# A change to a kernel

A Trainium2 kernel in raw Bass. Each change is traced through the code before it is run; then its result is given, and at the end why.

## The inputs

From the reference program:

~~~python
D_MODEL = 1024
BATCH = 1
SEQ = 256
DEPTH = 2
DEC_BATCH = 8
DEC_SEQ = 8
PAST_LEN = 2048
PAGE_SIZE = 128
D_MIX = 2 * D_MODEL
HG_WIDTH = D_MIX // 2
HG_KDIM = 128
HG_HEADS = HG_WIDTH // HG_KDIM
HG_VDIM = HG_WIDTH // HG_HEADS
HG_CHUNK = 32
LB_FLOOR = 1e-30
M_DINNER = D_MIX - HG_WIDTH
M_HEADDIM = 64
M_HEADS = M_DINNER // M_HEADDIM
M_DSTATE = 128
M_GROUPS = 2
CONV_W = 4
CONV_DIM = M_DINNER + 2 * M_GROUPS * M_DSTATE
M_CHUNK = 64
DT_MIN = 0.001
DT_MAX = 0.1
D_FF = 2816
EPS = 1e-6
PROJ_SIZES = (HG_HEADS * HG_KDIM, HG_HEADS * HG_KDIM, HG_HEADS * HG_VDIM, HG_HEADS * HG_VDIM, M_DINNER, CONV_DIM, M_HEADS)
D_PROJ = sum(PROJ_SIZES)
PROJ_SPLITS = tuple(int(s) for s in np.cumsum(PROJ_SIZES)[:-1])
kernel_name = "hymba_hgrn2_mamba2_macaron_step"
_drawn_inputs = setup_inputs
def setup_inputs(seed: int = 0) -> dict:
    key = jax.random.key(seed)
    ks = jax.random.split(key, 24)
    f32 = jnp.float32
    def nrm(k, shape, fan):
        return jax.random.normal(k, shape, f32) * (fan ** -0.5)
    def gauss(k, shape, s=1.0):
        return jax.random.normal(k, shape, f32) * s
    dt = jnp.exp(jax.random.uniform(ks[9], (DEPTH, M_HEADS), f32) * (math.log(DT_MAX) - math.log(DT_MIN)) + math.log(DT_MIN))
    return {
        "x_prompt": gauss(ks[0], (BATCH, SEQ, D_MODEL)),
        "x_sample": gauss(ks[1], (DEC_BATCH, DEC_SEQ, D_MODEL)),
        "state_hgrn": gauss(ks[2], (DEPTH, DEC_BATCH, HG_HEADS, HG_KDIM, HG_VDIM), 0.5),
        "state_ssm": gauss(ks[3], (DEPTH, DEC_BATCH, M_HEADS, M_HEADDIM, M_DSTATE), 0.5),
        "state_conv": gauss(ks[4], (DEPTH, DEC_BATCH, CONV_W - 1, CONV_DIM)),
        "w_in": nrm(ks[5], (DEPTH, D_MODEL, D_PROJ), D_MODEL),
        "hg_lb_logits": gauss(ks[6], (DEPTH, HG_HEADS * HG_KDIM)),
        "conv_w": nrm(ks[7], (DEPTH, CONV_W, CONV_DIM), CONV_W),
        "conv_b": gauss(ks[8], (DEPTH, CONV_DIM), 0.02),
        "dt_bias": dt + jnp.log(-jnp.expm1(-dt)),
        "a_log": jnp.log(jax.random.uniform(ks[10], (DEPTH, M_HEADS), f32, minval=1.0, maxval=16.0)),
        "d_skip": 1.0 + gauss(ks[11], (DEPTH, M_HEADS), 0.1),
        "hg_norm_w": 1.0 + gauss(ks[12], (DEPTH, HG_WIDTH), 0.05),
        "ssm_norm_w": 1.0 + gauss(ks[13], (DEPTH, M_DINNER), 0.05),
        "w_out": nrm(ks[14], (DEPTH, D_MIX, D_MODEL), D_MIX),
        "ffn1_w_gate": nrm(ks[15], (DEPTH, D_MODEL, D_FF), D_MODEL),
        "ffn1_w_up": nrm(ks[16], (DEPTH, D_MODEL, D_FF), D_MODEL),
        "ffn1_w_down": nrm(ks[17], (DEPTH, D_FF, D_MODEL), D_FF),
        "ffn2_w_gate": nrm(ks[18], (DEPTH, D_MODEL, D_FF), D_MODEL),
        "ffn2_w_up": nrm(ks[19], (DEPTH, D_MODEL, D_FF), D_MODEL),
        "ffn2_w_down": nrm(ks[20], (DEPTH, D_FF, D_MODEL), D_FF),
        "norm_gain": 1.0 + gauss(ks[21], (DEPTH, 6, D_MODEL), 0.05),
    }
def setup_inputs(seed=0):
    import zlib
    import numpy as np
    out = dict(_drawn_inputs(seed))
    spreads = {}
    factors = {}
    for name, (base, spread) in spreads.items():
        noise = np.random.default_rng([zlib.crc32(name.encode()), seed]).standard_normal(out[name].shape)
        drawn = base * np.exp(spread * noise) if base else spread * noise
        out[name] = __import__('jax').numpy.asarray(drawn.astype(out[name].dtype))
    for name, factor in factors.items():
        out[name] = (out[name] * factor).astype(out[name].dtype)
    return out
~~~

## The kernel

This version passes the check below. Parts that the changes do not touch are left out, as marked.

~~~python
from contextlib import ExitStack
import concourse.bass as bass
from concourse import mybir
F32 = mybir.dt.float32
F32R = mybir.dt.float32r
I32 = mybir.dt.int32
U8 = mybir.dt.uint8
ACT = mybir.ActivationFunctionType
ALU = mybir.AluOpType
ds = bass.ds
P = 128
LAYERS = 2
D = 1024
DT_ = D // P
SEQ = 256
NB, SL = 8, 8
NS = NB * SL
T = SEQ + NS
FF = 2816
FT = FF // P
KD = 128
HH_ = 8
HG = 4
MH, HD = 16, 64
PAIRS = MH // 2
CT = 12
# ... lines 27 to 36 left out
UNIT = 2048
U_UP1 = 0
U_DOWN1 = U_UP1 + FT
U_IN = U_DOWN1 + FT // 2
U_OUT = U_IN + 26
# ... lines 42 to 49 left out
STRIPS = (*(tuple((j, 32 * j, 32) for j in range(4)) for _ in range(6)), ((0, 32, 32), (2, 96, 32)), ((0, 64, 64), (1, 64, 64)))
C_GAIN, C_HGN, C_SSN, C_CB, C_CW, C_LBF, C_OML, C_DSK, C_DTB, C_A, C_END = (
    0, 48, 56, 64, 76, 124, 132, 140, 148, 164, 180)
NROW_A = 84
PROWC_AT = 128
TILES = ((0, 128), (128, 128), (256, 64))
TURNS = (0, 2, 1)
# ... lines 57 to 62 stand in the diff
    def __init__(self, ctx, nc, name, per_layer, before=0):
        self.sem = ctx.enter_context(nc.semaphore(name))
        self.per_layer, self.before = per_layer, before
    def after(self, l, n):
        return l * self.per_layer + (n + self.before)
# ... lines 68 to 70 left out
def build(nc, a, o, ctx):
# ... lines 72 to 80 left out
    at = base
    X, at = place("X", [P, DT_, T], F32, at)
    at_xh = at
    XH, at = place("XH", [P, DT_, T], F32R, at)
    at_xl = at
    XL, at = place("XL", [P, DT_, T], F32R, at)
    at_hh = at
    HH, at = place("HH", [P, FT, T], F32R, at)
    at_hl = at
    HL, at = place("HL", [P, FT, T], F32R, at)
    RAW, at = place("RAW", [P, 2, UNIT], F32, at)
    WH, at = place("WH", [P, 2, UNIT], F32R, at)
    WL, at = place("WL", [P, 2, UNIT], F32R, at)
    IDENT, at = place("IDENT", [P, P], F32, at)
    ONES, at = place("ONES", [P, P], F32, at)
    TRI, at = place("TRI", [P, P], F32, at)
    USTR, at = place("USTR", [P, P], F32, at)
    TRI8, at = place("TRI8", [NS, NS], F32, at)
    USTR8, at = place("USTR8", [NS, NS], F32, at)
    TRI8P, at = place("TRI8P", [NS, P], F32, at)
    MASK, at = place("MASK", [P, 8, P], U8, at)
    BLK4, at = place("BLK4", [NS, NB // 2], F32, at)
    SEL, at = place("SEL", [P, HG, P], F32, at)
    PALL, at = place("PALL", [P, LAYERS, C_END], F32, at)
    PAR, at = place("PAR", [P, C_END], F32, at)
    EPST, at = place("EPST", [P, 1], F32, at)
    FREE, at = place("FREE", [P, 1], F32, at)
    FREEV, at = place("FREEV", [P, 1], F32, at)
    at_cumt = at
    CUMT, at = place("CUMT", [32 + MH, T], F32, at)
    DTR, _ = place("DTR", [P, T], F32, at_cumt)
    RINV, at = place("RINV", [P, T], F32, at)
    WDT, at = place("WDT", [P, DT_, 32], F32, at)
    DSEL, at = place("DSEL", [P, MH], F32, at)
    DTT, at = place("DTT", [P, 3, MH], F32, at)
    DTW, at = place("DTW", [P, 5, 3, MH], F32, at)
    AT, at = place("AT", [P, 3, MH], F32, at)
    REM, at = place("REM", [P, 4, MH], F32, at)
    CUMS, at = place("CUMS", [P, 3, MH], F32, at)
    arena = at
    XROW, e = place("XROW", [P, 3, D], F32, arena)
# ... lines 122 to 133 left out
    MS, e = place("MS", [P, DT_, T], F32, arena)
    SQ, e = place("SQ", [P, DT_, T], F32, e)
# ... lines 136 to 140 left out
    YROW, _ = place("YROW", [P, 3, D], F32, at_sg)
# ... lines 142 to 153 left out
    SQO, _ = place("SQO", [P, HG, T], F32, at_w)
    FS, _ = place("FS", [P, HG, T], F32, at_w)
    RTO, _ = place("RTO", [P, T], F32, at_w + HG * T * 4)
    QM, _ = place("QM", [P, 2, HG, P], F32, e)
# ... lines 158 to 184 left out
    Z, _ = place("Z", [P, PAIRS, T], F32, at_hl + 8 * T * 4)
# ... lines 186 to 192 left out
    CS, _ = place("CS", [P, CT, 27], F32, at_ktok)
# ... lines 194 to 206 left out
    ST, _ = place("ST", [P, 2, 2, 2, P], F32, ebt)
# ... lines 208 to 216 left out
    SQS, _ = place("SQS", [P, PAIRS, T], F32, at_xb)
    PS = ctx.enter_context(nc.psum_tensor("PS", [P, 8, 512], F32))
# ... lines 219 to 222 left out
    def sig(name, per_layer=0, before=0):
        return Signal(ctx, nc, name, per_layer, before)
    consts_done = sig("consts_done")
    iota_done = sig("iota_done")
# ... lines 227 to 233 stand in the diff
    lb_exp = sig("lb_exp")
    const_step = sig("const_step")
    raw_landed = (sig("raw_landed0", 16 * UNITS // 2), sig("raw_landed1", 16 * UNITS // 2))
    hi_ready = sig("hi_ready", UNITS)
# ... lines 238 to 255 stand in the diff
    h_ready = sig("h_ready", FT, 2)
    hh_ready = sig("hh_ready", FT)
    hl_ready = sig("hl_ready", FT)
# ... lines 259 to 300 left out
    ah_ready = sig("ah_ready", 8)
    al_ready = sig("al_ready", 8)
# ... lines 303 to 366 left out
    def unit(u0, i=None, step=2):
        if i is None:
            return u0 % 2, u0, u0 // 2
        return u0 % 2, i * step + u0, i * (step // 2) + u0 // 2
    @block.sync
# ... lines 372 to 378 stand in the diff
            src = w[ds(l, 1), :, ds(c0, 256)].rearrange("o (k p) c -> p (o k) c", p=P)
            sp.dma_start(RAW[:, slot, :].rearrange("p (k c) -> p k c", c=256), src).then_inc(raw_landed[slot].sem, 16)
        def fetch_rows(l, w, u, r0):
            slot, n, _ = u
            sp.wait_ge(lo_ready.sem, lo_ready.after(l, n) + (1 - 2))
            src = w[ds(l, 1), ds(r0, 256), :].rearrange("o (k p) c -> p (o k) c", p=P)
            sp.dma_start(RAW[:, slot, :].rearrange("p (k c) -> p k c", c=D), src).then_inc(raw_landed[slot].sem, 16)
        def ffn(l, up, down, g, u_, d):
            for j in range(FT // 2):
                fetch_columns(l, a[g], unit(up, j), j * 256)
# ... lines 389 to 393 left out
        def ssm_state_in(l, i):
            sp.wait_ge(ms_stored[i % 3].sem, ms_stored[i % 3].after(l, i // 3 * 16))
# ... lines 396 to 398 left out
        def ssm_states_out(l, i):
            sp.wait_ge(spn_ready.sem, spn_ready.after(l, i + 1))
            sp.dma_start(o["ssm_prompt"][ds(l, 1), 0, 2 * i:2 * i + 2].rearrange("o h p n -> (o h p) n"),
                         SP[:, i % 2, :]).then_inc(sp_stored[i % 2].sem, 16)
            sp.wait_ge(ssm_new.sem, ssm_new.after(l, i + 1))
            sp.dma_start(o["ssm_sample"][ds(l, 1), :, 2 * i:2 * i + 2].rearrange("o b h p n -> (h p) (o b) n"),
                         SIN[i % 3][:]).then_inc(ms_stored[i % 3].sem, 16)
        for l in range(LAYERS):
# ... lines 407 to 415 left out
            for s in hs_stored:
                sp.wait_ge(s.sem, s.after(l, s.per_layer))
# ... lines 418 to 421 left out
            sp.wait_ge(xc_ready.sem, xc_ready.after(l, 2))
# ... lines 423 to 433 left out
        for c in range(4):
            d = slice(2 * P * c, 2 * P * c + 2 * P)
            sp.wait_ge(yout_ready.sem, 2 * c + 2)
            sp.dma_start(o["y_prompt"][0, :, d].rearrange("(n p) d -> p n d", p=P), YROW[:, 0:2, d]).then_inc(y_stored.sem, 16)
            sp.dma_start(o["y_sample"].rearrange("b t d -> (b t) d")[:, d], YROW[0:NS, 2, d]).then_inc(y_stored.sem, 16)
        sp.wait_ge(y_stored.sem, 128)
    @block.gpsimd
    def _(pool):
# ... lines 442 to 446 left out
        nc.gpsimd.tensor_tensor(DSEL[:], IDENT[:, 0:MH], IDENT[:, 32:32 + MH], ALU.add).then_inc(dsel_ready.sem, 1)
        for j in (2, 3):
            pool.wait_ge(dsel_ready.sem, j - 1)
            nc.gpsimd.tensor_tensor(DSEL[:], DSEL[:], IDENT[:, 32 * j:32 * j + MH], ALU.add).then_inc(dsel_ready.sem, 1)
        def blocked(src, n):
            return (src.rearrange("p (o v) -> p o v", o=1).broadcast_to([NS, NB // 2, n]),
                    BLK4[:].rearrange("p (b o) -> p b o", o=1).broadcast_to([NS, NB // 2, n]))
        def parted_queries(l, g):
            pool.wait_ge(w_ready.sem, w_ready.after(l, g * 16 + 16))
            nc.gpsimd.memset(QM[:], 0.0).then_inc(qm_ready.sem, 1)
            pool.wait_ge(qm_ready.sem, qm_ready.after(l, 3 * g + 1))
            for r in range(2):
                c = slice(SL * r, SL * r + SL)
# ... lines 460 to 465 stand in the diff
                pool.wait_ge(ohl_ready.sem, ohl_ready.after(l, 0))
            else:
                pool.wait_ge(w_ready.sem, w_ready.after(l, 16))
            one = ONES[:, 0:1].rearrange("p (a b) -> p a b", a=1).broadcast_to([P, HG, T])
# ... lines 470 to 490 left out
        def blocked_keys(g):
            nc.gpsimd.tensor_tensor(
                BMK[:], BTOK[0:NS, 2, g * P:(g + 1) * P].rearrange("p (o v) -> p o v", o=1).broadcast_to([NS, NB // 2, P]),
                BLK4[:].rearrange("p (b o) -> p b o", o=1).broadcast_to([NS, NB // 2, P]), ALU.mult).then_inc(bmk_ready.sem, 1)
# ... lines 495 to 539 left out
        def ffn(l, f):
            def pair(j, par):
                pool.wait_ge(sg_ready.sem, sg_ready.after(l, j) + 1)
                nc.gpsimd.tensor_tensor(SR[:, par], SG[:, par],
                                        RINV[:].rearrange("p (o t) -> p o t", o=1).broadcast_to([P, 2, T]),
                                        ALU.mult).then_inc(sr_ready.sem, 1)
            with pool.Fori(0, 5) as i:
                for s in range(2):
                    pair(i * 2 + (11 * f + s), s)
# ... lines 549 to 558 stand in the diff
            return nc.scalar.activation(out, in_, ACT.Copy, scale=scale)
        def split_hi(l, u):
            slot, n, k = u
            act.wait_ge(raw_landed[slot].sem, raw_landed[slot].after(l, k * 16 + 16))
            act.wait_ge(unit_done.sem, unit_done.after(l, n) + (1 - 2))
            copy(WH[:, slot, :], RAW[:, slot, :]).then_inc(hi_ready.sem, 1)
# ... lines 565 to 580 left out
        for s in (s2_stored, *hs_stored, *ms_stored, *sp_stored):
            copy(FREE[:], EPST[:]).then_inc(s.sem, 16)
            act.wait_ge(s.sem, 16)
        for n in (0, 2):
            t0, tn = TILES[n]
            act.wait_ge(x_turned.sem, n + 1)
            copy(X[:, :, t0:t0 + tn],
                 PS[:, 2 * n:2 * n + 2, :].rearrange("p b (k t) -> p (b k) t", t=P)[:, :, 0:tn]).then_inc(x_ready.sem, 1)
# ... lines 589 to 598 stand in the diff
            to, ready = (HH, ah_ready) if i == 1 else (XH, xh_ready)
            for n, k in enumerate(ENTRY):
                x_of(l, i, n)
                copy(to[:, k], X[:, k], gain(l, 2 * i, k)).then_inc(ready.sem, 1)
                nc.scalar.activation(SQ[:, k], X[:, k], ACT.Square).then_inc(presq_ready.sem, 1)
                if n == 3:
                    split_hi(l, unit((U_UP1, U_IN, U_UP2)[i] + 1))
# ... lines 606 to 612 stand in the diff
                    act.wait_ge(xn_ready.sem, xn_ready.after(l, 2 * c + 2))
                    copy(XH[:, 2 * c:2 * c + 2], XN[:, 2 * c:2 * c + 2]).then_inc(xh_ready.sem, 1)
        def post_norm(l, i, last_unit):
            nc.scalar.preload_act_table_set("natural_log_exp_and_others")
            for m in range(DT_):
                if m < DT_ - 1:
                    act.wait_ge(bank_done.sem, bank_done.after(l, 7 * i + m + 1))
# ... lines 620 to 626 stand in the diff
                split_hi(l, ahead(gate))
                act.wait_ge(gr_ready.sem, gr_ready.after(l, j) + 1)
                nc.scalar.activation(SG[:, par], SG[:, par], ACT.Silu).then_inc(sg_ready.sem, 1)
                split_hi(l, ahead(up_))
                act.wait_ge(h_ready.sem, h_ready.after(l, j) + 1)
                copy(HH[:, ds(j * 2 - 22 * f, 2), :], HF[:, par]).then_inc(hh_ready.sem, 1)
            with act.Fori(0, 5) as i:
                for s in range(2):
                    pair(i * 2 + (11 * f + s), s, unit(up + 2 * s, i, 4), unit(up + 2 * s + 1, i, 4))
            act.wait_ge(unit_done.sem, unit_done.after(l, up + 20) + 1)
# ... lines 637 to 641 left out
            copy(HH[:, 20:22, :], HF[:, 0]).then_inc(hh_ready.sem, 1)
# ... lines 643 to 656 left out
        def projected(l, g, c):
# ... lines 658 to 662 left out
            ps = PS[:, b:b + 2, 0:T]
            h = slice(2 * (c % 2), 2 * (c % 2) + 2)
            pre, kf, qf, vf, go = PROJ[g]
            if c < 2:
                if g == 0:
# ... lines 668 to 671 left out
                    h, ps = slice(0, HG), FS[:]
                nc.scalar.activation(pre[:, h], ps, ACT.Sigmoid).then_inc(fsig_ready.sem, 1)
                nc.scalar.activation(kf[:, h], ps, ACT.Sigmoid, scale=-1.0).then_inc(fsig_ready.sem, 1)
            elif c < 4:
                if g == 0 and c == 2:
                    return
                copy(qf[:, h], ps, QSCALE).then_inc(q_ready.sem, 1)
            elif c < 6:
                copy(vf[:, h], ps).then_inc(v_ready.sem, 1)
            else:
                nc.scalar.activation(go[:, h], ps, ACT.Silu).then_inc(go_ready.sem, 1)
            if g:
                split_hi(l, ahead(u))
        def conv_input(l, j):
# ... lines 686 to 689 left out
            copy(XB[:, 2 * j:2 * j + 2, CW - 1:PADP], PS[:, 6:8, 0:SEQ]).then_inc(xb_ready.sem, 1)
# ... lines 691 to 693 left out
        def values(l, g):
            for j, n in enumerate(TURNS):
                tn = TILES[n][1]
                act.wait_ge(vturn_ready.sem, vturn_ready.after(l, g * 3 + j + 1))
                copy(VTOK[0:tn, n, :], PS[0:tn, 4 + j % 2, :]).then_inc(vtok_ready.sem, 1)
        def newest_tap(l, q):
# ... lines 700 to 703 left out
            for c in range(4):
                k = 4 * q + c
                nc.scalar.activation(ACC[q][:, c, 0:CVW], XB[:, k, CW - 1:XBW], ACT.Identity, bias=col(C_CB + k),
                                     scale=col(C_CW + 3 * CT + k)).then_inc(acc_ready.sem, 1)
# ... lines 708 to 719 left out
        def hgrn(l, g):
# ... lines 721 to 737 left out
            for j, n in enumerate(TURNS):
                tn = TILES[n][1]
                act.wait_ge(kturn_ready.sem, kturn_ready.after(l, g * 3 + j + 1))
                copy(KTOK[0:tn, n, :], PS[0:tn, j, :]).then_inc(ktok_ready.sem, 1)
# ... lines 742 to 744 left out
            copy(S1[:], PS[:, 4, :].rearrange("p (h v) -> p h v", v=KD)).then_inc(s1_ready.sem, 1)
# ... lines 746 to 762 left out
            nc.scalar.activation(RTO[:], PS[:, 4, 0:T], ACT.Ln, bias=EPST[:], scale=1.0 / KD).then_inc(oroot_ready.sem, 1)
            act.wait_ge(oroot_ready.sem, oroot_ready.after(l, g + 1))
            nc.scalar.activation(RTO[:], RTO[:], ACT.Exp, scale=-0.5).then_inc(orinv_ready.sem, 1)
# ... lines 766 to 773 left out
            copy(HH[:, 4 * g:4 * g + 4, :], SQO[:]).then_inc(ohh_ready.sem, 1)
# ... lines 775 to 777 left out
        def softplus(l):
            nc.scalar.preload_act_table_set("natural_log_exp_and_others")
            for f in range(2):
                for r, n in ROWS:
# ... lines 782 to 784 left out
                    else:
                        act.wait_ge(dt_exp.sem, dt_exp.after(l, 2))
                        nc.scalar.activation(DTW[r, 3, n], DTW[r, 2, n], ACT.Ln, bias=1.0).then_inc(dt_exp.sem, 1)
        def mamba(l):
# ... lines 789 to 796 left out
            for r in (slice(0, MH), slice(32, 32 + MH)):
                copy(CUMT[r, :], PS[r, 0, 0:T]).then_inc(cum_ready.sem, 1)
            for r, n in ROWS:
                copy(CUMS[r, n], PS[r, 1, 64:112].rearrange("p (n h) -> p n h", h=MH)[:, n]).then_inc(cum_ready.sem, 1)
# ... lines 801 to 806 left out
            copy(CO[:].rearrange("p (b c) -> p b c", b=3), PS[0:27, 0:3, :]).then_inc(co_ready.sem, 1)
# ... lines 808 to 822 left out
            def tokens(j):
# ... lines 824 to 826 left out
                copy(BTOK[0:tn, n, :], PS[0:tn, 5 if j == 1 else 2, 0:2 * P]).then_inc(btok_ready.sem, 1)
# ... lines 828 to 836 left out
            copy(HT1[:].rearrange("p (g c) -> p g c", g=2), PS[:, 4:6, :]).then_inc(ht1_ready.sem, 1)
            nc.scalar.preload_act_table_set("exp_and_others")
            act.wait_ge(ecx_ready.sem, ecx_ready.after(l, 1))
            for i in range(PAIRS):
# ... lines 841 to 843 left out
                copy(HTS[:].rearrange("p (c b) n -> p c (b n)", c=2), PS[:, 6:8, :]).then_inc(hts_ready.sem, 1)
# ... lines 845 to 847 left out
                for s in range(2):
                    for h in range(2):
                        c = P * s + HD * h
                        copy(YX[:, s, h], PS[:, 1, c:c + HD], ECX[:, s, 2 * i + h:2 * i + h + 1]).then_inc(yx_ready.sem, 1)
                act.wait_ge(sp_stored[i % 2].sem, sp_stored[i % 2].after(l, i // 2 * 16))
                copy(SP[:, i % 2], PS[:, 1, 2 * P:3 * P]).then_inc(spn_ready.sem, 1)
# ... lines 854 to 866 left out
            nc.scalar.activation(SQS[:, 0:2], SQS[:, 0:2], ACT.Exp, scale=-0.5).then_inc(srinv_ready.sem, 1)
            split_hi(l, unit(U_OUT + 2))
            act.wait_ge(co_stored.sem, co_stored.after(l, 32))
            for c in range(4):
# ... lines 871 to 873 left out
                copy(HH[:, 8 + 2 * c:10 + 2 * c, :], Z[:, 2 * c:2 * c + 2]).then_inc(yh_ready.sem, 1)
# ... lines 875 to 898 left out
        for c in range(4):
            d = slice(2 * P * c, 2 * P * c + 2 * P)
            act.wait_ge(yout_turned.sem, c + 1)
            copy(YROW[:, 0:2, d], PS[:, 2 * c, :].rearrange("p (n d) -> p n d", n=2)).then_inc(yout_ready.sem, 1)
            copy(YROW[0:NS, 2, d], PS[0:NS, 2 * c + 1, 0:2 * P]).then_inc(yout_ready.sem, 1)
    @block.vector
    def _(dve):
        V = nc.vector
        def split_lo(l, u):
            slot, n, _ = u
            dve.wait_ge(hi_ready.sem, hi_ready.after(l, n) + 1)
            V.tensor_tensor(WL[:, slot, :], RAW[:, slot, :], WH[:, slot, :].bitcast(F32), ALU.subtract).then_inc(lo_ready.sem, 1)
# ... lines 911 to 919 left out
        V.memset(ONES[:], 1.0).then_inc(const_step.sem, 1)
        V.memset(EPST[:], EPS).then_inc(const_step.sem, 1)
# ... lines 922 to 931 left out
        V.scalar_tensor_tensor(TRI8[:], FIX[0:NS, 0:NS], 8.0, TRI[0:NS, 0:NS], ALU.is_lt, ALU.mult).then_inc(const_step.sem, 1)
        V.scalar_tensor_tensor(USTR8[:], FIX[0:NS, 0:NS], 8.0, USTR[0:NS, 0:NS], ALU.is_lt, ALU.mult).then_inc(const_step.sem, 1)
# ... lines 934 to 953 left out
        V.tensor_copy(X[:, :, t0:t0 + tn],
                      PS[:, 2:4, :].rearrange("p b (k t) -> p (b k) t", t=P)[:, :, 0:tn]).then_inc(x_ready.sem, 1)
# ... lines 956 to 974 left out
        def lower_bounds():
            dve.wait_ge(lb_exp.sem, 2)
            V.tensor_tensor(LBW[:, 5], LBW[:, 3], LBW[:, 4], ALU.add).then_inc(lb_step.sem, 1)
# ... lines 978 to 983 left out
            V.tensor_tensor(LBW[:, 5], LBW[:, 3], LBW[:, 4], ALU.add).then_inc(lb_step.sem, 1)
# ... lines 985 to 989 left out
            V.tensor_scalar(PALL[:, :, C_OML:C_OML + 8], LBW[:, 0:2], -1.0, 1.0, ALU.mult, ALU.add).then_inc(lb_step.sem, 1)
            V.tensor_scalar(PALL[:, :, C_A:C_A + MH], PALL[:, :, C_A:C_A + MH], -1.0, None, ALU.mult).then_inc(lb_step.sem, 1)
            dve.wait_ge(lb_step.sem, 13)
        def pre_norm(l):
            dve.wait_ge(rinv_ready.sem, rinv_ready.after(l, 3))
            def low(c):
                dve.wait_ge(xh_ready.sem, xh_ready.after(l, SPLIT_AT[1] + c + 1))
                V.tensor_tensor(XL[:, 2 * c:2 * c + 2], XN[:, 2 * c:2 * c + 2], XH[:, 2 * c:2 * c + 2].bitcast(F32),
                                ALU.subtract).then_inc(xl_ready.sem, 1)
            for k in range(DT_):
                V.scalar_tensor_tensor(XN[:, k], X[:, k], gain(l, 2, k), RINV[:], ALU.mult, ALU.mult).then_inc(xn_ready.sem, 1)
# ... lines 1001 to 1006 left out
        def low_gained(l, i, n):
            k = ENTRY[n]
            if i == 1:
                dve.wait_ge(ah_ready.sem, ah_ready.after(l, n + 1))
            else:
                dve.wait_ge(xh_ready.sem, xh_ready.after(l, SPLIT_AT[i] + n + 1))
            hi, lo = (HH, HL) if i == 1 else (XH, XL)
            V.scalar_tensor_tensor(lo[:, k], X[:, k], gain(l, 2 * i, k), hi[:, k].bitcast(F32), ALU.mult, ALU.subtract
                                   ).then_inc((al_ready if i == 1 else xl_ready).sem, 1)
        def post_norm(l, i, last_unit):
            for m in range(1, DT_ - 1):
# ... lines 1018 to 1020 left out
                V.tensor_tensor(SQ[:, 0], SQ[:, 0], SQ[:, m], ALU.add).then_inc(sqsum_ready.sem, 1)
            dve.wait_ge(rinv_ready.sem, rinv_ready.after(l, 2 * i + 2))
            j = (1, 2, 0)[i]
            low = (lambda n: None) if i == 2 and l + 1 == LAYERS else (lambda n: low_gained(l + (i == 2), j, n))
            order = ENTRY if l + 1 < LAYERS or i < 2 else END
            def scale(n):
                k = order[n]
                if k == 6:
# ... lines 1029 to 1042 stand in the diff
            if i < 2:
                split_lo(l, unit(last_unit + 2))
            elif l + 1 < LAYERS:
                split_lo(l + 1, unit(1))
        def ffn(l, f, up, down):
            def pair(j, par, hl, gate, up_):
# ... lines 1049 to 1051 left out
                V.tensor_tensor(SG[:, par], PS[:, 4 * par:4 * par + 2, 0:T],
                                RINV[:].rearrange("p (o t) -> p o t", o=1).broadcast_to([P, 2, T]), ALU.mult).then_inc(gr_ready.sem, 1)
# ... lines 1054 to 1059 left out
                V.tensor_tensor(HL[:, hl, :], HF[:, par], HH[:, hl, :].bitcast(F32), ALU.subtract).then_inc(hl_ready.sem, 1)
# ... lines 1061 to 1089 left out
        def decays(l, g):
            pre, kf = PROJ[g][0:2]
            dve.wait_ge(fsig_ready.sem, fsig_ready.after(l, g * 4 + 2))
            for h in range(HG):
                w = [col(g * 4 + (b + h)) for b in (C_OML, C_LBF)]
                V.tensor_scalar(pre[:, h], pre[:, h], w[0], w[1], ALU.mult, ALU.add).then_inc(fk_ready.sem, 1)
                V.tensor_scalar(kf[:, h], kf[:, h], w[0], None, ALU.mult).then_inc(fk_ready.sem, 1)
        def older_tap(l, q, j):
            for c in range(4):
# ... lines 1099 to 1104 left out
                V.scalar_tensor_tensor(acc, XB[:, k, j:j + CVW], col(C_CW + CT * j + k), acc, ALU.mult, ALU.add).then_inc(tap_ready.sem, 1)
# ... lines 1106 to 1115 left out
        def hgrn(l, g):
            PRE, KF, QF, _, GO = PROJ[g]
# ... lines 1118 to 1154 left out
            for h in range(HG):
# ... lines 1156 to 1163 left out
                V.tensor_tensor(s, s, PS[:, 4:6, :], ALU.add).then_inc(snew_ready.sem, 1)
# ... lines 1165 to 1182 left out
            V.tensor_tensor(HL[:, c, :], SQO[:], HH[:, c, :].bitcast(F32), ALU.subtract).then_inc(ohl_ready.sem, 1)
            beside(15)
        def first_projected(l):
            dve.wait_ge(unit_done.sem, unit_done.after(l, U_IN + 2))
            for c in range(2):
                V.tensor_tensor(FS[:, 2 * c:2 * c + 2], PS[:, 2 * c:2 * c + 2, 0:T],
                                RINV[:].rearrange("p (o t) -> p o t", o=1).broadcast_to([P, 2, T]), ALU.mult).then_inc(fs_ready.sem, 1)
        def dt_first(l):
            dve.wait_ge(dturn_ready.sem, dturn_ready.after(l, 1))
            for r, n in ROWS:
                V.tensor_tensor(DTW[r, 0, n], PS[r, 0, T:T + 48].rearrange("p (n h) -> p n h", h=MH)[:, n],
                                PAR[r, C_DTB:C_DTB + MH].rearrange("p (o h) -> p o h", o=1).broadcast_to([r.stop, n.stop - n.start, MH]),
                                ALU.add).then_inc(dt_step.sem, 1)
# ... lines 1196 to 1226 left out
        def mamba(l):
# ... lines 1228 to 1248 left out
            def weigh(i):
# ... lines 1250 to 1255 left out
                V.tensor_tensor(s, s, GM[0:NS, 2, g:g + 1, 0:NS].broadcast_to([NS, 2, NS]), ALU.mult).then_inc(st_ready.sem, 1)
            weigh(0)
            for i in range(PAIRS):
# ... lines 1259 to 1263 left out
                V.tensor_tensor(s, s, PS[:, 2:4, :], ALU.add).then_inc(ssm_new.sem, 1)
# ... lines 1265 to 1269 left out
                V.scalar_tensor_tensor(XC[:, i], XC[:, i], col(C_DSK + i), PS[:, 0, 0:T], ALU.mult, ALU.add).then_inc(ydone.sem, 1)
# ... lines 1271 to 1274 left out
            for g in range(2):
                dve.wait_ge(sqs_ready.sem, sqs_ready.after(l, g + 1))
                s = SQS[:, 4 * g:4 * g + 2]
                V.tensor_tensor(s, s, SQS[:, 4 * g + 2:4 * g + 4], ALU.add).then_inc(sqssum_ready.sem, 1)
            for g in range(2):
                dve.wait_ge(sqssum_ready.sem, sqssum_ready.after(l, g + 1))
                V.tensor_tensor(SQS[:, 4 * g], SQS[:, 4 * g], SQS[:, 4 * g + 1], ALU.add).then_inc(sqssum_ready.sem, 1)
# ... lines 1282 to 1334 left out
    def _(pe):
        def hold_clock(bank, count):
            for _ in range(count):
                q = pe.matmul(PS[:, bank, T:T + P], IDENT[:], IDENT[:], start=True, stop=True)
            return q
        pe.wait_ge(const_step.sem, 6)
        hold_clock(7, 5)
        for _ in range(2):
# ... lines 1343 to 1349 stand in the diff
            q.then_inc(x_turned.sem, 1)
        pe.wait_ge(params_in.sem, 16 * 9)
        for l in range(LAYERS):
            pe.transpose(PS[:, 6, l * NROW_A:(l + 1) * NROW_A], PROWA[:, l, :], IDENT[0:NROW_A, 0:NROW_A])
            pe.transpose(PS[:, 7, l * 48:(l + 1) * 48], PROWB[:, l, :], IDENT[0:48, 0:48])
        pe.matmul(PS[:, 7, PROWC_AT:PROWC_AT + 6 * MH], ONES[0:1, :], PROWC[:].rearrange("p n l h -> p (n l h)"), start=True, stop=True
                  ).then_inc(params_turned.sem, 1)
        pe.wait_ge(x_ready.sem, x_ready.before)
        hold_clock(4, 4)
        def dense(out, slot, c, hi, lo, first, last_):
            wh, wl = WH[:, slot, c:c + P], WL[:, slot, c:c + P]
            pe.matmul(out, wh, hi, start=first, stop=False)
            pe.matmul(out, wh, lo, start=False, stop=False)
            return pe.matmul(out, wl, hi, start=False, stop=last_)
        def by_columns(l, u, banks, hi=XH, lo=XL):
            slot, n, _ = u
            pe.wait_ge(lo_ready.sem, lo_ready.after(l, n) + 1)
            for s, b in enumerate(banks):
                for k in range(DT_):
# ... lines 1369 to 1400 stand in the diff
            pe.wait_ge(lo_ready.sem, lo_ready.after(l, n) + 1)
            for kk in range(2):
                hi, lo = ((HH[:, k + kk, :], HL[:, k + kk, :]) if isinstance(k, int) else
                          (HH[:, ds(k + kk, 1), :].rearrange("p o t -> p (o t)"), HL[:, ds(k + kk, 1), :].rearrange("p o t -> p (o t)")))
                for m in range(DT_):
                    q = dense(PS[:, m, 0:T], slot, kk * D + m * P, hi, lo, first and kk == 0, False)
            q.then_inc(unit_done.sem, 1)
        def by_rows_last(l, u, k):
            slot, n, _ = u
            pe.wait_ge(lo_ready.sem, lo_ready.after(l, n) + 1)
            for m in range(DT_):
                for kk in range(2):
                    q = dense(PS[:, m, 0:T], slot, kk * D + m * P, HH[:, k + kk, :], HL[:, k + kk, :], False, kk == 1)
                q.then_inc((bank_done if m < DT_ - 1 else unit_done).sem, 1)
        def post_stat(l, i):
            pe.wait_ge(postsq_ready.sem, postsq_ready.after(l, 8 * i + 5))
            hold_clock(4, 3).then_inc(bank_free.sem, 1)
            for m in (0, DT_ - 1):
# ... lines 1419 to 1422 left out
                for b in range(2):
                    q = pe.matmul(PS[:, b, T:T + HALF_T], ONES[:], SQ[:, m, b * HALF_T:(b + 1) * HALF_T], start=(m == 0), stop=(m > 0))
            q.then_inc(stat_ready.sem, 1)
# ... lines 1426 to 1432 stand in the diff
                pe.wait_ge(root_ready.sem, root_ready.after(l, 4 * f + 1))
                by_columns(l, unit(up + 3, i, 4), (6, 7))
                pe.wait_ge(h_ready.sem, h_ready.after(l, i * 2 + (11 * f + 2)) + (1 - 2))
                by_columns(l, unit(up + 4, i, 4), (0, 1))
                by_columns(l, unit(up + 5, i, 4), (2, 3))
            pe.wait_ge(h_ready.sem, h_ready.after(l, 11 * f + 10))
            pe.wait_ge(hl_ready.sem, hl_ready.after(l, 11 * f + 9))
            slot, n, _ = unit(down)
            pe.wait_ge(lo_ready.sem, lo_ready.after(l, n) + 1)
            for m in (4, 5, 6, 7, 0, 1, 2, 3):
                if m == 0:
                    pe.wait_ge(h_ready.sem, h_ready.after(l, 11 * f + 11))
                for kk in range(2):
                    q = dense(PS[:, m, 0:T], slot, kk * D + m * P, HH[:, kk, :], HL[:, kk, :], kk == 0, False)
# ... lines 1447 to 1464 left out
        def turn(src, n, bank, sem):
            t0, tn = TILES[n]
            for h in range(HG):
                q = pe.transpose(PS[0:tn, bank, h * KD:(h + 1) * KD], src[:, h, t0:t0 + tn], IDENT[:])
            q.then_inc(sem.sem, 1)
        def first_heads(l):
            for c in range(8):
# ... lines 1472 to 1474 left out
                if c == 6:
                    pe.wait_ge(q_first.sem, q_first.after(l, 1))
                if c == 7:
# ... lines 1478 to 1484 stand in the diff
                    half_unit(l, unit(U_IN + c), 6, 0)
                    pe.wait_ge(dtr_ready.sem, dtr_ready.after(l, 1))
                    pe.wait_ge(fs_ready.sem, fs_ready.after(l, 1))
                    pe.wait_ge(dsel_ready.sem, 3)
                    for n, (t0, tn) in enumerate(TILES):
                        q = pe.matmul(PS[0:tn, 0, T + n * MH:T + (n + 1) * MH], DTR[:, t0:t0 + tn], DSEL[:], start=True, stop=True)
                    q.then_inc(dturn_ready.sem, 1)
                    half_unit(l, unit(U_IN + c), 7, 1)
# ... lines 1493 to 1605 left out
        def mamba(l):
# ... lines 1607 to 1737 left out
            slot, n, _ = unit(U_OUT + 1)
# ... lines 1739 to 1752 left out
        for l in range(LAYERS):
            ffn(l, 0, U_UP1, U_DOWN1)
            first_heads(l)
            for g in range(2):
                hgrn(l, g)
            mamba(l)
            ffn(l, 1, U_UP2, U_DOWN2)
        for c in range(4):
            pe.wait_ge(x_ready.sem, x_ready.after(LAYERS, 0) - 6 + 2 * c)
            for kk in range(2):
                for n, (t0, tn) in enumerate(TILES):
                    d = n * 2 * P + kk * P if n < 2 else kk * P
                    q = pe.transpose(PS[0:tn, 2 * c + n // 2, d:d + P], X[:, 2 * c + kk, t0:t0 + tn], IDENT[:])
            q.then_inc(yout_turned.sem, 1)
_INS = ("x_prompt", "x_sample", "state_hgrn", "state_ssm", "state_conv", "w_in", "hg_lb_logits", "conv_w", "conv_b",
        "dt_bias", "a_log", "d_skip", "hg_norm_w", "ssm_norm_w", "w_out", "ffn1_w_gate", "ffn1_w_up", "ffn1_w_down",
        "ffn2_w_gate", "ffn2_w_up", "ffn2_w_down", "norm_gain")
_OUTS = (("y_prompt", (1, SEQ, D)), ("y_sample", (NB, SL, D)),
         ("hgrn_prompt", (LAYERS, 1, HH_, KD, KD)), ("ssm_prompt", (LAYERS, 1, MH, HD, P)),
         ("conv_prompt", (LAYERS, 1, CW - 1, CT * P)), ("hgrn_sample", (LAYERS, NB, HH_, KD, KD)),
         ("ssm_sample", (LAYERS, NB, MH, HD, P)), ("conv_sample", (LAYERS, NB, CW - 1, CT * P)))
# ... lines 1774 to 1783 left out
    return tuple(r.results[0][name] for name, _ in _OUTS)
~~~

## The check

Each version is built for the chip and then run in the instruction-level simulator with its race detector on. The run must end, and the outputs must be finite and agree with the reference within bounds. A version can fail by a data race, a semaphore race, a deadlock, NaN or inf, wrong values, a read of memory that it has not written, or a refusal by the build. The simulator fills memory that was never written with NaN and refuses most reads of bytes that still belong to an earlier tile.

## Change 1, to the kernel above

~~~diff
--- before.py
+++ after.py
@@ -57,6 +57,7 @@
 SPARE = ((0, 0, 192), (1, 192, 128))
 ENTRY, END = (7, 0, 1, 2, 3, 4, 5, 6), tuple(range(DT_))
 SPLIT_AT = (0, 8, 12)
+POOL_ADDS, DVE_ADDS = (2, 4, 6), (0, 1, 3, 5, 7)
 HALF_T = T // 2
 ROWS = ((slice(0, 128), slice(0, 2)), (slice(0, 64), slice(2, 3)))
 class Signal:
@@ -227,7 +228,7 @@
     params_in = sig("params_in")
     params_turned = sig("params_turned")
     params_done = sig("params_done")
-    x_rows_in = tuple(sig(f"x_rows_in{n}") for n in range(3))
+    x_rows_in = tuple(sig(f"x_rows_in{n}") for n in range(2))
     bank_free = sig("bank_free", 6)
     x_turned = sig("x_turned")
     lb_step = sig("lb_step")
@@ -238,18 +239,19 @@
     lo_ready = sig("lo_ready", UNITS, 2)
     unit_done = sig("unit_done", UNITS, 2)
     par_ready = sig("par_ready", 1)
-    presq_ready = sig("presq_ready", 24)
+    presq_ready = sig("presq_ready", 27)
     bank_done = sig("bank_done", 3 * (DT_ - 1))
     postsq_ready = sig("postsq_ready", 3 * DT_)
     sqsum_ready = sig("sqsum_ready", 3 * (DT_ - 2))
-    stat_ready = sig("stat_ready", 6)
+    stat_ready = sig("stat_ready", 9)
     root_ready = sig("root_ready", 6)
     rinv_ready = sig("rinv_ready", 6)
     scaled_ready = sig("scaled_ready", 24)
     xn_ready = sig("xn_ready", 8)
     xh_ready = sig("xh_ready", 20)
     xl_ready = sig("xl_ready", 20)
-    x_ready = sig("x_ready", 24, 3)
+    x_ready = sig("x_ready", 15, 3)
+    xp_ready = sig("xp_ready", 9)
     gr_ready = sig("gr_ready", FT)
     sg_ready = sig("sg_ready", FT)
     sr_ready = sig("sr_ready", FT)
@@ -372,7 +374,7 @@
     def _(sp):
         for n in range(2):
             sp.dma_start(XROW[:, n, :], a["x_prompt"][0, n * P:(n + 1) * P, :]).then_inc(x_rows_in[n].sem, 16)
-        sp.dma_start(XROW[0:NS, 2, :], a["x_sample"].rearrange("b t d -> (b t) d")).then_inc(x_rows_in[2].sem, 16)
+        sp.dma_start(XROW[0:NS, 2, :], a["x_sample"].rearrange("b t d -> (b t) d")).then_inc(x_rows_in[1].sem, 16)
         def fetch_columns(l, w, u, c0):
             slot, n, _ = u
             sp.wait_ge(lo_ready.sem, lo_ready.after(l, n) + (1 - 2))
@@ -460,6 +462,11 @@
                 nc.gpsimd.tensor_copy(
                     QM[:, r].rearrange("p h (j c) -> p h j c", c=32)[:, :, :, c],
                     W[:, 0, :, SEQ:T].rearrange("p h (j c) -> p h j c", c=2 * SL)[:, :, :, c]).then_inc(qm_ready.sem, 1)
+        def adds(l, i):
+            for n in POOL_ADDS:
+                k = ENTRY[n]
+                pool.wait_ge(scaled_ready.sem, scaled_ready.after(l, 8 * i + n + 1))
+                nc.gpsimd.tensor_tensor(X[:, k], X[:, k], MS[:, k], ALU.add).then_inc(xp_ready.sem, 1)
         def hgrn(l, g):
             if g == 0:
                 pool.wait_ge(unit_done.sem, unit_done.after(l, U_IN + 1))
@@ -549,10 +556,14 @@
             pair(11 * f + 10, 0)
         for l in range(LAYERS):
             ffn(l, 0)
+            adds(l, 0)
             for g in range(2):
                 hgrn(l, g)
             mamba(l)
+            adds(l, 1)
             ffn(l, 1)
+            if l + 1 < LAYERS:
+                adds(l, 2)
     @block.scalar
     def _(act):
         def copy(out, in_, scale=1.0):
@@ -589,10 +600,13 @@
         split_hi(0, unit(0))
         act.wait_ge(lb_step.sem, 3)
         def x_of(l, i, n):
-            act.wait_ge(x_ready.sem, x_ready.after(l, 8 * i + n - 7) if i or l else x_ready.before)
-        def inverse_root(l, n, to, ps):
-            act.wait_ge(stat_ready.sem, stat_ready.after(l, n))
-            nc.scalar.activation(to, ps, ACT.Ln, bias=EPST[:], scale=1.0 / D).then_inc(root_ready.sem, 1)
+            if n in POOL_ADDS and (i or l):
+                act.wait_ge(xp_ready.sem, xp_ready.after(l, 3 * i - 3 + POOL_ADDS.index(n) + 1))
+            else:
+                act.wait_ge(x_ready.sem, x_ready.after(l, 5 * i - 5 + DVE_ADDS.index(n) + 1) if i or l else x_ready.before)
+        def inverse_root(l, n, at, count, to, ps):
+            act.wait_ge(stat_ready.sem, stat_ready.after(l, at))
+            nc.scalar.activation(to, ps, ACT.Ln, bias=EPST[:], scale=1.0 / count).then_inc(root_ready.sem, 1)
             act.wait_ge(root_ready.sem, root_ready.after(l, n))
             nc.scalar.activation(RINV[:], RINV[:], ACT.Exp, scale=-0.5).then_inc(rinv_ready.sem, 1)
         def pre_norm(l, i):
@@ -606,7 +620,9 @@
             if l == 0 and i == 0:
                 nc.scalar.activation(LBW[:, 3:5], LBW[:, 3:5], ACT.Exp).then_inc(lb_exp.sem, 1)
                 nc.scalar.activation(PALL[:, :, C_A:C_A + MH], PALL[:, :, C_A:C_A + MH], ACT.Exp).then_inc(lb_exp.sem, 1)
-            inverse_root(l, 2 * i + 1, RINV[:], PS[:, 7, 0:T])
+            act.wait_ge(stat_ready.sem, stat_ready.after(l, 3 * i + 1))
+            copy(SQ[:, ENTRY[0]], PS[:, 7, 0:T]).then_inc(presq_ready.sem, 1)
+            inverse_root(l, 2 * i + 1, 3 * i + 2, 32 * D, RINV[:], PS[:, 7, 0:T])
             if i == 1:
                 split_hi(l, ahead(unit(U_IN)))
                 for c in range(4):
@@ -620,7 +636,7 @@
                 else:
                     act.wait_ge(unit_done.sem, unit_done.after(l, last_unit + 1))
                 nc.scalar.activation(SQ[:, m], PS[:, m, 0:T], ACT.Square).then_inc(postsq_ready.sem, 1)
-            inverse_root(l, 2 * i + 2, RINV[:].rearrange("p (b t) -> p b t", b=2), PS[:, 0:2, T:T + HALF_T])
+            inverse_root(l, 2 * i + 2, 3 * i + 3, D, RINV[:].rearrange("p (b t) -> p b t", b=2), PS[:, 0:2, T:T + HALF_T])
         def ffn(l, f, up, down):
             def pair(j, par, gate, up_):
                 act.wait_ge(unit_done.sem, unit_done.after(l, gate[1]) + 1)
@@ -1029,14 +1045,18 @@
                     dve.wait_ge(bank_free.sem, bank_free.after(l, 2 * i + 2))
                 V.scalar_tensor_tensor(MS[:, k], PS[:, k, 0:T], gain(l, 2 * i + 1, k), RINV[:], ALU.mult, ALU.mult).then_inc(scaled_ready.sem, 1)
             def add(n):
+                if n in POOL_ADDS and order is ENTRY:
+                    return
                 k = order[n]
                 dve.wait_ge(scaled_ready.sem, scaled_ready.after(l, 8 * i + n + 1))
                 V.tensor_tensor(X[:, k], X[:, k], MS[:, k], ALU.add).then_inc(x_ready.sem, 1)
             scale(0)
             for n in range(DT_):
-                if n + 1 < DT_:
+                if n and n + 1 < DT_:
                     scale(n + 1)
                 add(n)
+                if n == 0:
+                    scale(1)
                 if n:
                     low(n - 1)
             low(DT_ - 1)
@@ -1343,7 +1363,7 @@
             pe.matmul(PS[:, 5, 0:8], ONES[:], ONES[:, 0:8], start=True, stop=True).then_inc(unit_done.sem, 1)
         pe.wait_ge(consts_done.sem, 1)
         for n, (t0, tn) in enumerate(TILES):
-            pe.wait_ge(x_rows_in[n].sem, 16)
+            pe.wait_ge(x_rows_in[min(n, 1)].sem, 32 if n else 16)
             for k in range(DT_):
                 c = (k % 4) * P
                 q = pe.transpose(PS[:, 2 * n + k // 4, c:c + tn], XROW[0:tn, n, k * P:(k + 1) * P], IDENT[0:tn, 0:tn])
@@ -1369,32 +1389,40 @@
                     q = dense(PS[:, b, 0:T], slot, k * 256 + s * P, hi[:, k], lo[:, k], k == 0, k == DT_ - 1)
             q.then_inc(unit_done.sem, 1)
         def by_arrival(l, u, banks, i):
+            def low_ready(n):
+                if i == 1:
+                    pe.wait_ge(al_ready.sem, al_ready.after(l, n + 1))
+                else:
+                    pe.wait_ge(xl_ready.sem, xl_ready.after(l, SPLIT_AT[i] + n + 1))
             slot, n, _ = u
             pe.wait_ge(lo_ready.sem, lo_ready.after(l, n) + 1)
-            hi, lo, rounded, ready, before = (HH, HL, ah_ready, al_ready, 0) if i == 1 else (XH, XL, xh_ready, xl_ready, SPLIT_AT[i])
+            hi, lo, rounded, before = (HH, HL, ah_ready, 0) if i == 1 else (XH, XL, xh_ready, SPLIT_AT[i])
             for n, k in enumerate(ENTRY):
-                if n == 0:
-                    pe.wait_ge(rounded.sem, rounded.after(l, before + 1))
-                    pe.matmul(PS[:, banks[0], 0:T], WH[:, slot, k * 256:k * 256 + P], hi[:, k], start=True, stop=False)
-                    pe.matmul(PS[:, banks[0], 0:T], WL[:, slot, k * 256:k * 256 + P], hi[:, k], start=False, stop=False)
-                    pe.wait_ge(ready.sem, ready.after(l, before + 1))
-                    pe.matmul(PS[:, banks[0], 0:T], WH[:, slot, k * 256:k * 256 + P], lo[:, k], start=False, stop=False)
-                    q = dense(PS[:, banks[1], 0:T], slot, k * 256 + P, hi[:, k], lo[:, k], True, False)
-                else:
-                    pe.wait_ge(ready.sem, ready.after(l, before + n + 1))
-                    for s, b in enumerate(banks):
-                        q = dense(PS[:, b, 0:T], slot, k * 256 + s * P, hi[:, k], lo[:, k], False, n == DT_ - 1)
+                pe.wait_ge(rounded.sem, rounded.after(l, before + n + 1))
+                for s, b in enumerate(banks):
+                    c = slice(k * 256 + s * P, k * 256 + s * P + P)
+                    pe.matmul(PS[:, b, 0:T], WH[:, slot, c], hi[:, k], start=(n == 0), stop=False)
+                    pe.matmul(PS[:, b, 0:T], WL[:, slot, c], hi[:, k], start=False, stop=False)
+                low_ready(n)
+                for s, b in enumerate(banks):
+                    c = slice(k * 256 + s * P, k * 256 + s * P + P)
+                    q = pe.matmul(PS[:, b, 0:T], WH[:, slot, c], lo[:, k], start=False, stop=(n == DT_ - 1))
                 if n == DT_ - 1:
                     q.then_inc(unit_done.sem, 1)
-                pe.wait_ge(presq_ready.sem, presq_ready.after(l, 8 * i + n + 1))
-                q = pe.matmul(PS[:, 7, 0:T], ONES[:], SQ[:, k], start=(n == 0), stop=(n == DT_ - 1))
+                if n % 4 == 3:
+                    pe.wait_ge(presq_ready.sem, presq_ready.after(l, 9 * i + n + 1))
+                    for j, kk in enumerate(ENTRY[n - 3:n + 1]):
+                        q = pe.matmul(PS[32 * j:32 * j + 32, 7, 0:T], ONES[:, 0:32], SQ[:, kk], start=(n == 3), stop=(n > 3))
             q.then_inc(stat_ready.sem, 1)
-        def half_unit(l, u, bank, s):
+        def joined_stat(l, i):
+            pe.wait_ge(presq_ready.sem, presq_ready.after(l, 9 * i + 9))
+            pe.matmul(PS[:, 7, 0:T], ONES[:], SQ[:, ENTRY[0]], start=True, stop=True).then_inc(stat_ready.sem, 1)
+        def half_unit(l, u, bank, s, part=range(DT_), hi=XH, lo=XL):
             slot, n, _ = u
             pe.wait_ge(lo_ready.sem, lo_ready.after(l, n) + 1)
-            for k in range(DT_):
-                q = dense(PS[:, bank, 0:T], slot, k * 256 + s * P, XH[:, k], XL[:, k], k == 0, k == DT_ - 1)
-            if s:
+            for k in part:
+                q = dense(PS[:, bank, 0:T], slot, k * 256 + s * P, hi[:, k], lo[:, k], k == 0, k == DT_ - 1)
+            if s and part[-1] == DT_ - 1:
                 q.then_inc(unit_done.sem, 1)
         def by_rows(l, u, k, first=False):
             slot, n, _ = u
@@ -1426,7 +1454,10 @@
             hold_clock(6, 12).then_inc(bank_free.sem, 1)
         def ffn(l, f, up, down):
             by_arrival(l, unit(up), (0, 1), 2 * f)
-            by_columns(l, unit(up + 1), (2, 3))
+            half_unit(l, unit(up + 1), 2, 0, range(0, 4))
+            joined_stat(l, 2 * f)
+            half_unit(l, unit(up + 1), 2, 0, range(4, 8))
+            half_unit(l, unit(up + 1), 3, 1)
             with pe.Fori(0, 5) as i:
                 pe.wait_ge(h_ready.sem, h_ready.after(l, i * 2 + (11 * f + 1)) + (1 - 2))
                 by_columns(l, unit(up + 2, i, 4), (4, 5))
@@ -1478,7 +1509,12 @@
                     pe.wait_ge(q_ready.sem, q_ready.after(l, 1))
                 if c == 0:
                     by_arrival(l, unit(U_IN), (0, 1), 1)
-                elif c < 3:
+                elif c == 1:
+                    half_unit(l, unit(U_IN + 1), 2, 0, range(0, 4), HH, HL)
+                    joined_stat(l, 1)
+                    half_unit(l, unit(U_IN + 1), 2, 0, range(4, 8), HH, HL)
+                    half_unit(l, unit(U_IN + 1), 3, 1, range(0, 8), HH, HL)
+                elif c == 2:
                     by_columns(l, unit(U_IN + c), (2 * c, 2 * c + 1), HH, HL)
                 elif c == 3:
                     pe.wait_ge(xl_ready.sem, xl_ready.after(l, SPLIT_AT[2]))
~~~

### Trace

1. The diff, hunk by hunk:
 - New constants `POOL_ADDS` = (2, 4, 6) and `DVE_ADDS` = (0, 1, 3, 5, 7).
 - `x_rows_in` shrinks to two semaphores.
 - `presq_ready` goes to 27 per layer and `stat_ready` to 9. `x_ready` goes to 15 (before 3), and `xp_ready` is new at 9.
 - The x_sample load increments `x_rows_in[1]`.
 - Pool gains `adds`, which writes `X[:, k]` from `X` and `MS`, called after ffn 0, after mamba, and after ffn 1 except in the last layer.
 - ACT: `x_of` chooses between two semaphores; `inverse_root` gets `at` and `count`; `pre_norm` copies bank 7 into `SQ[:, 7]`.
 - DVE: `add` returns for Pool's chunks when `order is ENTRY`; `scale(1)` moves behind `add(0)`.
 - PE: the row waits change; `by_arrival` is reordered and sums squares in four 32-partition strips of bank 7; `joined_stat` is new; `half_unit` gains a range and operands; `ffn` and `first_heads` call these.

2. Row loads. Two DMAs add 16 each to `x_rows_in[1]`, and PE waits for 32 for both n = 1 and n = 2. Can 32 be met while one load is in flight? The total is exactly 32, so it cannot. n = 0 waits for 16 on its own semaphore, which only one DMA raises.

3. Strip sums. At n = 3, chunks 7, 0, 1, 2 go with `start=True` to partitions 0-31, 32-63, 64-95 and 96-127 of bank 7. At n = 7, chunks 3 to 6 are added with `start=False`. Does one start clear another strip? The Trainium skill's PSUM page says the clear covers the bank times the 32-partition quadrants written, so the four starts are separate. K = 128 and M = 32, with output starts 0/32/64/96, are legal. Each row of a strip holds that strip's column sum; `ONES` over 128 rows then gives 32 times the full sum, and `count` is `32 * D`. The arithmetic holds.

4. Is `SQ[:, 7]` overwritten while PE reads it? ACT first waits `stat_ready.after(l, 3 * i + 1)`, which the last strip matmul increments. `joined_stat` then waits `presq_ready.after(l, 9 * i + 9)`, the increment on that ACT copy, so its write to bank 7 follows ACT's read. Counts: presq has 8 + 1 = 9 per pre-norm, 27 per layer; stat has 3i+1 and 3i+2 before and 3i+3 after, 9 per layer. `by_arrival` waits 9i+4 and 9i+8. These agree.

5. Could PE, ACT and DVE wait in a circle? ACT reaches its wait on stat 3i+1 after issuing all eight rounded copies and the `split_hi` at n == 3. DVE's lows need those copies, and `split_lo` needs that `split_hi`. PE's first `half_unit` needs only that `split_lo`. Nothing it needs sits behind ACT's wait, and `joined_stat` comes midway. In `half_unit(..., 3, 1)` the range ends at 7, so `unit_done` rises once; the s = 0 calls raise nothing. No cycle appears.

6. Pool adds. For i = 0, n = 2, k = 1, Pool waits `scaled_ready` 3, the scale of position 2. ACT's `x_of(l, 1, 2)` waits xp 0 + 0 + 1 = 1, then n = 4 waits 2 and n = 6 waits 3. The DVE side waits x_ready 3 + 1, 2, 3, 4, 5. For l = 1, i = 0: x_ready is 3 + 15 - 5 + 1 = 14, and layer 0 had 3 + 10 = 13 before its i = 2 adds. xp is 9 - 3 + 1 = 7, after six. DVE's low of a Pool chunk waits `ah_ready` or `xh_ready`, raised by an ACT copy that itself followed `xp_ready`. All operands are SBUF, legal for Pool. Later arena writers over MS are partly left out.

7. DVE order. n = 0 runs add(0) then scale(1); n = 1 runs scale(2), add(1), low(0). The last is n = 7: add(7), low(6), then low(7). Each `scaled_ready` count 8i+n+1 still names position n, so the move does no harm.

8. Last layer, i = 2. Here `order` is `END`, so the early return in `add` is not taken: DVE adds all eight chunks and Pool makes none, as `if l + 1 < LAYERS` says. x_ready runs: 3 before, 18 after layer 0, 23 and 28 after i = 0 and 1 of layer 1, then 29 to 36 for chunks 0 to 7.

9. Who waits on those? The output loop on PE, untouched by the diff: `pe.wait_ge(x_ready.sem, x_ready.after(LAYERS, 0) - 6 + 2 * c)`. With 15 per layer, `after(2, 0)` is 2 * 15 + 3 = 33, so the waits are 27, 29, 31, 33. Chunks 2c and 2c + 1 are added only at 30, 32, 34, 36. Before the change the same line gave 51 - 6 = 45, and the count before the last adds was 3 + 24 + 16 = 43, so 45 meant exactly two adds. The last layer now issues 18 increments against a nominal 15, and the line is three short.

10. Does another wait on PE cover this? For c = 0 the count is already 28 before the last post-norm, so 27 holds no one. PE's last earlier work is `post_stat(1, 2)`, whose printed waits concern `postsq_ready`; its end is `stat_ready` and `hold_clock(6, 12).then_inc(bank_free.sem, 1)`. DVE's scales come later still, behind `rinv_ready`, which ACT derives from that stat. So PE can transpose `X[:, 0:2]` into banks 0 and 1 while DVE has yet to read `PS[:, 0, 0:T]` and write `X[:, 0]`, and while ACT may still read `PS[:, 0:2, T:T + HALF_T]`. Transpose columns 0 to 511 cover those columns.

11. A left-out line inside `post_stat` could only precede its stat matmuls. It cannot wait for adds that depend on that stat. At c = 1, 29 needs only chunk 0, while `X[:, 2]` and `X[:, 3]` are added at 31 and 32. At c = 3, 33 leaves chunks 5, 6 and 7 open while PE reads 6 and 7. Each of the four groups is short.

12. Weighing. The pre-norm work, shared row semaphore and Pool adds close on printed lines, apart from the hidden arena writers. The stale output wait leaves X and PSUM banks 0 and 1 accessed by PE, DVE and ACT with no order, on every schedule. Stale outputs would follow too, but the race detector should meet the unordered accesses first. The forecast is a data race at the output transposes.

Verdict before the run: it fails with a data race (chance of passing: 3 in 100).

### Result

The version failed with a data race.

~~~text
PsumBankConflict: PSUM bank conflict (core 0): PE WRITE(PS) and the earlier DVE READ(PS) both use PSUM bank 0, partitions 0-31, and nothing orders them: the earlier instruction is DVE instruction #145 and engine PE is only synchronized with DVE instructions through #144.
Prior Instruction I-3116 : DVE TensorScalarPtr out=[dt.float32@MS_95_set:[[2560, 128], [1, 320]]] in=[dt.float32@PS_set:[[4096, 128], [1, 320]], dt.float32@PALL_67_set+8:[[360, 128], [1, 1]], dt.float32@RINV_74_set:[[320, 128], [1, 320]]] op0=AluOpType.mult reverse0=False op1=AluOpType.mult reverse1=False apply_transpose=False is_tensor_scalar_addr=False is_scalar_tensor_tensor=True is_tensor_tensor_scan=False negate_second_output=False  update:S[scaled_ready]++1
Current Instruction I-5694 :  PE Matmult wait:S[ah_ready]>=1 out=[dt.float32@PS_set:[[4096, 128], [1, 320]]] in=[dt.float32r@HH_52_set+2240:[[7040, 128], [1, 320]], dt.float32r@WH_55_set+3840:[[4096, 128], [1, 128]]] start_tensor_calc=True stop_tensor_calc=False tile_size=(128, 128) tile_position=(0, 0) 
~~~

## Trying a fix

PE's first matmul of `by_arrival` with i = 1 writes bank 0 behind `ah_ready` >= 1. DVE #145 is the scale of k = 0, which reads bank 0; PE is ordered only through #144, which is `add(0)`. `scale(1)`, whose k is `ENTRY[1]` = 0, used to precede `add(0)`, so the chain x_ready, ACT copy, `ah_ready` covered it. The change moved it behind. Bank 1 has the same gap: `scale(2)` reads it, and its first matmul lost the wait for the first low part. PE must follow each read; `scaled_ready` names them, at 8(i - 1) + 2 and + 3, for every pre-norm but the very first. Waiting there keeps the early add. Step 9's stale output wait is a second slip: the counts must be 30, 32, 34, 36.

~~~diff
--- before.py
+++ after.py
@@ -1401,4 +1401,6 @@
                 pe.wait_ge(rounded.sem, rounded.after(l, before + n + 1))
                 for s, b in enumerate(banks):
+                    if n == 0 and (i or l):
+                        pe.wait_ge(scaled_ready.sem, scaled_ready.after(l, 8 * i - 6 + s))
                     c = slice(k * 256 + s * P, k * 256 + s * P + P)
                     pe.matmul(PS[:, b, 0:T], WH[:, slot, c], hi[:, k], start=(n == 0), stop=False)
@@ -1795,5 +1797,5 @@
             ffn(l, 1, U_UP2, U_DOWN2)
         for c in range(4):
-            pe.wait_ge(x_ready.sem, x_ready.after(LAYERS, 0) - 6 + 2 * c)
+            pe.wait_ge(x_ready.sem, x_ready.after(LAYERS, 0) - 3 + 2 * c)
             for kk in range(2):
                 for n, (t0, tn) in enumerate(TILES):
~~~

The new waits put bank 0 behind `scale(1)` and bank 1 behind `scale(2)` in all three pre-norms. For i = 0 in layer 1 they are 24 - 6 = 18 and 19, the last post-norm's second and third scales. Those scales need nothing from the waiting matmuls, so no cycle forms. Output waits become 33 - 3 + 2c, after both adds of each pair. The remaining risk is in left-out arena writers and other waits that the first fault hid. Chance of passing: 82 in 100.

The patched version passed the check.

The pass confirms the two edits together: the run ends with right values and the detector finds no unordered pair. It tests neither edit alone, and the patched version was not run on a chip. The patch cures the fault. It gives up the overlap of the first matmuls on banks 0 and 1 with `scale(1)` and `scale(2)`, and keeps the early `add(0)`. Putting `scale(1)` back before `add(0)` would cover bank 0 only.

## Why change 1 failed

The deciding rule is the message's: two engines may use one bank and the same partitions only in an order that something enforces. Before the change, DVE's program order put bank 0's read ahead of the signal, and the first low part's wait guarded bank 1. The Trainium skill's PSUM page says such an overlap raises `PSUM_COLLISION` with wrong read data, so a chip could go wrong when the accesses overlap. A matmul that lands before the scale has read also overwrites the values that the scale needs, with no overlap in time.

The trace in hindsight. The outcome was reached by another cause: steps 9 to 11 named the stale output wait, while the reported pair lies in layer 0's second pre-norm. That second fault is real by count (27 against 30), was never reported by a run, and is mended in the patched version by `- 3`.

Step 7 is false: "so the move does no harm"; the move exposes bank 0. Step 12 is false: "The pre-norm work ... close on printed lines"; banks 0 and 1 stay open there. Its forecast of a race "at the output transposes" missed the place. Step 10 is false for bank 1: "Transpose columns 0 to 511 cover those columns"; there they take 0 to 255, while ACT reads 320 to 479, though the bank is shared. Step 10 also leans on left-out `post_stat` lines.

To carry over. When a change swaps an engine's PSUM read with the instruction that signals another engine, or hoists matmuls above a wait, list for each bank the last reader and check that the remaining wait implies that read, besides checking semaphore counts.
